# A change to a kernel

A Trainium2 kernel in Tile. Each change is traced through the code before it is run; then its result is given, and at the end why.

## The inputs

From the reference program:

~~~python
D_MODEL = 2048
BATCH = 1
SEQ = 256
DEPTH = 1
N_MIXERS = 2
HEAD_DIM = 128
GDN_QK_HEADS = D_MODEL // HEAD_DIM
GDN_V_HEADS = 2 * GDN_QK_HEADS
GDN_CONV = 4
GDN_CHUNK = 64
GDN_DQK = GDN_QK_HEADS * HEAD_DIM
GDN_DV = GDN_V_HEADS * HEAD_DIM
GDN_CONV_CH = 2 * GDN_DQK + GDN_DV
GDN_IN = GDN_CONV_CH + GDN_DV + 2 * GDN_V_HEADS
NSA_Q_HEADS = D_MODEL // HEAD_DIM
NSA_KV_HEADS = NSA_Q_HEADS // 4
NSA_GROUP = NSA_Q_HEADS // NSA_KV_HEADS
N_BRANCH = 3
CMP_LEN = 32
CMP_STRIDE = 16
SLC_LEN = 64
SLC_TOP = 16
WINDOW = 512
NSA_QBLOCK = 64
NSA_DQ = NSA_Q_HEADS * HEAD_DIM
NSA_DKV = NSA_KV_HEADS * HEAD_DIM
NSA_IN = NSA_DQ + 6 * NSA_DKV + NSA_Q_HEADS * N_BRANCH
_FF_RAW = -(-8 * D_MODEL // 3)
D_FF = -(-_FF_RAW // 256) * 256
ROPE_THETA = 10000.0
POS_OFFSET_MAX = 32768
LN_EPS = 1e-5
NORM_EPS = 1e-6
ALPHA_DN = (2 * DEPTH) ** 0.25
BETA_DN = (8 * DEPTH) ** -0.25
CHUNK = 64
CONV_WIDTH = D_MODEL
CONV_K = 3
SSM_WIDTH = D_MODEL // 2
SSM_GROUP = 16
SSM_STATE = 64
def setup_inputs(seed=0):
    out = dict(first_inputs(seed))
    for name, value in second_inputs(seed + 1).items():
        if name != "x":
            out[name + "_2"] = value
    return out
def setup_inputs(seed=0):
    import zlib
    import numpy as np
    out = dict(_drawn_inputs(seed))
    spreads = {}
    factors = {'mod_b': 4.884,
     'ln_b': 3.617,
     'gdn_norm_w': 3.353,
     'norm_g_2': 5.887,
     'a_re_2': 64.0,
     'a_im_2': 64.0,
     'log_dt_2': 64.0,
     'b_re_2': 64.0,
     'b_im_2': 64.0,
     'c_re_2': 64.0,
     'c_im_2': 64.0,
     'b_glu_2': 200.0,
     'final_g_2': 22.039,
     'd_skip_2': 4.817,
     'w_glu_2': 7.005,
     'w_out_b_2': 4.262}
    for name, (base, spread) in spreads.items():
        noise = np.random.default_rng([zlib.crc32(name.encode()), seed]).standard_normal(out[name].shape)
        drawn = base * np.exp(spread * noise) if base else spread * noise
        out[name] = __import__('jax').numpy.asarray(drawn.astype(out[name].dtype))
    for name, factor in factors.items():
        out[name] = (out[name] * factor).astype(out[name].dtype)
    return out
~~~

## The kernel

This version passes the check below. Parts that the changes do not touch are left out, as marked.

~~~python
import math
from contextlib import ExitStack
import numpy as np
import concourse.bass as bass
import concourse.tile as tile
from concourse import mybir
F32 = mybir.dt.float32
F32R = mybir.dt.float32r
I32 = mybir.dt.int32
AF = mybir.ActivationFunctionType
OP = mybir.AluOpType
T = 256
D = 2048
KD = D // 128
# ... lines 15 to 17 left out
HG = NV // NG
# ... lines 19 to 22 left out
LN_EPS = 1e-5
NORM_EPS = 1e-6
# ... lines 25 to 46 left out
FFN_KO = [("gu", f + h * KF) for f in range(KO // 2) for h in range(2)]
TWO_KO = [IN2["u"] + i for i in range(8)] + [IN2[n] + f for f in range(2) for n in ("v", "cg", "bg", "za")][:6]
def plan():
    units = []
    def add(blocks):
        for i in range(0, len(blocks), U):
            units.append(blocks[i:i + U])
    def outer(name, fts):
        for kt in range(KD):
            add([(name, kt, ft) for ft in fts])
    add([("gi", kt, ft) for kts in START_K for tiles in START for _, ft in tiles for kt in kts])
    add([("gi", kt, ft) for _, ft in REST for kt in range(KD)])
    for a in (0, 16):
        add([("go", kt, ft) for ft in range(KD) for kt in range(a, a + 16)])
    outer("gu", [ft for _, ft in FFN_KO])
    for g in range(2):
        f0 = KO // 2 if g == 0 else FG
        add([("gu", kt, f + h * KF) for f in range(f0, FG * (g + 1)) for h in range(2) for kt in range(KD)])
        add([("gd", kt, ft) for ft in range(KD) for kt in range(FG * g, FG * (g + 1))])
    outer("wi", TWO_KO)
    add([("wi", kt, IN2[n] + f) for f in range(1, 16) for n in ("v", "cg", "bg", "za")
         if IN2[n] + f not in TWO_KO for kt in range(KD)])
    add([b for f in range(8) for b in [("wg", kt, f) for kt in range(8)]
         + [("wi", kt, IN2["zb"] + f) for kt in range(KD)]])
    add([b for f in range(16) for b in [("wi", kt, IN2["ga"] + f) for kt in range(KD)]
         + [("wa", kt, f) for kt in range(16)] + [("wi", kt, IN2["gb"] + f) for kt in range(KD)]
         + [("wb", kt, f) for kt in range(8)]])
    add([("wo", kt, f) for f in range(16) for kt in range(16)])
    return units
def rsqrt(nc, pool, dst, src, n, name):
# ... lines 77 to 81 left out
    v.tensor_scalar(i, src.bitcast(I32), 1, None, op0=OP.logical_shift_right)
    v.tensor_scalar(y.bitcast(I32), i, -1.0, 1597463007.0, op0=OP.mult, op1=OP.add)
    v.tensor_scalar(h, src, -0.5, None, op0=OP.mult)
    for k in range(3):
        v.tensor_tensor(t, y, y, op=OP.mult)
        v.tensor_tensor(t, t, h, op=OP.mult)
        v.scalar_tensor_tensor(dst if k == 2 else y, t, 1.5, y, op0=OP.add, op1=OP.mult)
EXP_C = [1.0 / math.factorial(k) for k in range(9)]
def exp_exact(nc, pool, dst, src, like, name):
# ... lines 91 to 97 left out
    X, N, P, I = view(x), view(n), view(p), view(i)
    v.tensor_scalar(X, src, -87.0, 88.0, op0=OP.max, op1=OP.min)
# ... lines 100 to 108 left out
    v.tensor_scalar(I, I, 23, None, op0=OP.logical_shift_left)
    v.scalar_tensor_tensor(dst, P, 1.0, I.bitcast(F32), op0=OP.add, op1=OP.mult)
class Scratch:
    def __init__(self, tile_, first):
        self.t, self.i = tile_, first
    def tile(self, shape, dtype, name=None):
        v = self.t[:shape[0], self.i, :int(np.prod(shape[1:]))]
        self.i += 1
        return v if dtype == F32 else v.bitcast(dtype)
class Timed:
    def __init__(self, eng, name, K):
        self.eng, self.name, self.K = eng, name, K
    def __getattr__(self, fn):
        f = getattr(self.eng, fn)
        def call(*a, **k):
            f(*a, **k)
            return self.K.spent(self.name, fn, a, k)
        self.__dict__[fn] = call
        return call
class Engines:
    def __init__(self, nc, K):
# ... lines 130 to 137 stand in the diff
        self.nc = Engines(tc.nc, self)
        self.t = {n: 0.0 for n in ("tensor", "vector", "scalar", "gpsimd", "dma")}
        self.cur = None
        self.slots, self.slot_of, self.nslot = [0.0] * 5, {}, 0
        self.units = plan()
        self.off = np.cumsum([0] + [len(u) * 128 * 128 for u in self.units])
        pool = lambda **k: ctx.enter_context(tc.tile_pool(**k))
        self.const = pool(name="const", bufs=1)
        self.wpool = pool(name="wpool", bufs=1)
        self.big = pool(name="big", bufs=1)
        self.psum = pool(name="psum", bufs=1, space=bass.MemoryType.PSUM)
        self.dram = pool(name="dram", bufs=1, space=bass.MemoryType.DRAM)
        self.PF, self.RAW, self.WB = 8, 6, 5
        self.loaded = self.split_done = 0
        self.raw, self.hl = {}, {}
        self.u, self.b = -1, 0
        self.gens = []
        self.flags, self.released, self.there = {}, {}, {}
        self.m_open = []
        self.nfront = 0
        self.alive = {}
    def load_to(self, n):
        n = min(n, len(self.units))
        while self.loaded < n:
# ... lines 162 to 165 left out
            src = bass.AP(tensor=w.tensor, offset=w.offset + int(self.off[u]),
                          ap=[[nb * 128, 128], [1, nb * 128]])
            self.nc.sync.dma_start(r[:, :nb].rearrange("p b f -> p (b f)"), src)
            self.raw[u] = r
            self.loaded += 1
    def split_to(self, n):
        n = min(n, len(self.units))
        while self.split_done < n:
# ... lines 174 to 180 left out
            now, c = self.t["tensor"], nb * 128
            vec = max(now, self.t["vector"]) + 0.13 + c * 0.00105
            eng = self.nc.vector if vec <= max(now, self.t["gpsimd"]) + 0.12 + c * 0.0022 else self.nc.gpsimd
            eng.tensor_tensor(l[:, :nb], r[:, :nb], h[:, :nb].bitcast(F32), op=OP.subtract)
# ... lines 185 to 199 left out
    def mm3(self, ps, key, xh, xl, start, stop):
        h, l = self.block(key)
        t = self.nc.tensor
        t.matmul(ps, lhsT=h, rhs=xh, start=start, stop=False, skip_group_check=True)
        t.matmul(ps, lhsT=h, rhs=xl, start=False, stop=False, skip_group_check=True)
        t.matmul(ps, lhsT=l, rhs=xh, start=False, stop=stop, skip_group_check=True)
    def job(self, ps, name, ft, kts, xh, xl, clear=True):
        for i, kt in enumerate(kts):
            self.mm3(ps, (name, kt, ft), xh(kt), xl(kt), clear and i == 0, i == len(kts) - 1)
    def spent(self, name, fn, a, k):
        t = self.t
        out = a[0] if a else k.get("out")
        n = int(np.prod(out.shape[1:]))
        names = [x.tensor.name for x in a + tuple(k.values()) if hasattr(x, "tensor")]
        after = max([self.there.get(x, 0.0) for x in names[name == "tensor":]])
# ... lines 215 to 218 left out
        else:
            if name == "tensor":
                rhs = k.get("rhs", out)
# ... lines 222 to 230 left out
            t[name] = max(after, t[name]) + c
            end = t[name] + lat
            for x in names:
                if x in self.slot_of:
                    self.slots[self.slot_of[x]] = max(self.slots[self.slot_of[x]], end)
        self.there[out.tensor.name] = end
# ... lines 237 to 246 stand in the diff
        now = t["tensor"]
# ... lines 248 to 254 stand in the diff
                except StopIteration:
                    if self.gens.index(s) < self.nfront:
                        self.nfront -= 1
                    self.gens.remove(s)
                    break
                finally:
                    self.cur = None
                if c is None:
                    break
    def idle(self, done, what):
        n = 0
        while not done():
            t0, g0 = dict(self.t), len(self.gens)
            self.step()
            if self.t == t0 and len(self.gens) == g0:
                self.t["tensor"] += 0.3
            n += 1
            assert n < 20000, (what, [s.gen.__name__ for s in self.gens])
    def drain(self):
        self.idle(lambda: all(s.low for s in self.gens), "drain")
    def at(self, t):
        self.cur.ready = max(self.cur.ready, t)
    def ahead(self, dst, src, eng=None):
        r = self.cur.ready
        t = (eng or self.nc.sync).dma_start(dst, src)
        self.cur.ready = r
        return t
    def get(self, tag, n):
        while self.alive.get(tag, 0) >= n:
            yield None
        self.alive[tag] = self.alive.get(tag, 0) + 1
        rel = self.released.setdefault(tag, [0.0] * n)
        t = rel.pop(0)
        if self.cur and t > self.cur.ready:
            self.at(t)
            yield 1
    def put(self, tag, k=1):
        self.alive[tag] -= k
        self.released[tag] += [self.cur.ready if self.cur else self.t["tensor"]] * k
    def flag(self, key):
        self.flags[key] = self.cur.ready if self.cur else self.t["tensor"]
    def wait(self, *keys):
        while not all(k in self.flags for k in keys):
            yield None
        t = max([self.flags[k] for k in keys], default=0.0)
        if t > self.cur.ready:
            self.at(t)
            yield 1
    def need(self, *keys):
        self.idle(lambda: all(k in self.flags for k in keys), keys)
        self.t["tensor"] = max(self.t["tensor"], *[self.flags[k] for k in keys])
    def ps_m(self, shape=(128, 2, T), name="psm", readers=1):
# ... lines 307 to 309 left out
        self.m_open.append([readers])
# ... lines 311 to 314 left out
    def ps_s(self, shape=(128, 512), name="pss"):
        p = self.psum.tile(list(shape), F32, tag="s", name=name, bufs=5)
        self.slot_of = {n: i for n, i in self.slot_of.items() if i != self.nslot % 5}
        self.slot_of[p[:].tensor.name] = self.nslot % 5
        self.nslot += 1
        return p
# ... lines 321 to 323 left out
    def constants(self):
        nc, A, c = self.nc, self.A, self.const
        def get(name, shape, eng=None):
            t = c.tile(shape, F32, name="c_" + name)
            (eng or nc.scalar).dma_start(t[:], A[name])
            return t
        self.cvec = get("cvec", [128, KD])
        self.modb = get("modb", [128, 6, KD])
        self.ident = get("ident", [128, 128])
        self.mask = get("mask", [128, 128])
        nc.vector.tensor_scalar(self.mask[:], self.mask[:], 8192.0, -8192.0, op0=OP.mult, op1=OP.add)
        self.convw = get("convw", [128, 64, 4])
        self.small = get("small", [128, 1])
# ... lines 337 to 340 left out
        self.lng = get("lng", [128, 2, KD])
        self.lnb = get("lnb", [128, 2, KD])
        self.gains = get("gains", [128, 2, KD])
        self.convw2 = get("convw2", [128, 16, 3])
        self.s5d = get("s5d", [128, 8])
        self.bglu = get("bglu", [128, 8])
        nc.vector.tensor_scalar(self.bglu[:], self.bglu[:], 0.5, None, op0=OP.mult)
# ... lines 348 to 354 stand in the diff
        nc.scalar.activation(self.cond[:], self.cvec[:], AF.Silu)
        self.modv = c.tile([128, 6, KD], F32, name="modv")
        nc.vector.tensor_scalar(self.modb[:, 1], self.modb[:, 1], 1.0, None, op0=OP.add)
        nc.vector.tensor_scalar(self.modb[:, 2], self.modb[:, 2], 1.0, None, op0=OP.add)
        nc.vector.tensor_scalar(self.modb[:, 4], self.modb[:, 4], 1.0, None, op0=OP.add)
        nc.vector.tensor_scalar(self.modb[:, 5], self.modb[:, 5], 1.0, None, op0=OP.add)
    def modulate(self, sp):
# ... lines 362 to 364 left out
        def load(i):
            kt, q = divmod(i, 4)
            if kt < KD:
                m = sp.tile([128, 4, 256], F32, tag="mod", name="mod", bufs=9)
                mods[i] = m, self.ahead(m[:], self.A["moda"][kt, :, 4 * q:4 * q + 4])
                if q == 3:
                    xs[kt] = sp.tile([128, T], F32, tag="x", name="x", bufs=3)
                    self.ahead(xs[kt][:], self.A["xt"][:, kt])
# ... lines 373 to 375 left out
        for kt in range(KD):
            two = [sp.tile([128, 256], F32, tag="two", name="two", bufs=4) for _ in range(2)]
            acc = [sp.tile([128, 256], F32, tag="acc", name="acc", bufs=4) for _ in range(2)]
            for q in range(4):
                m, t = mods.pop(4 * kt + q)
                self.at(t)
                yield 1
                load(4 * kt + q + 6)
# ... lines 384 to 394 left out
            x = xs.pop(kt)
            g.tensor_tensor(two[0][:], two[0][:], acc[1][:], op=OP.add)
            yield 1
            ps = self.ps_s((128, 2, 128))
            for s in range(2):
                for i, a in enumerate((acc[0], two[0])):
                    nc.tensor.matmul(ps[:, s], lhsT=a[:, 128 * s:128 * s + 128], rhs=self.ones[:],
                                     start=i == 0, stop=i == 1, skip_group_check=True)
            mv = self.modv
            for s in (1, 0):
                v.tensor_tensor(mv[:, s, kt:kt + 1], ps[:, 1 - s, 0:1], self.modb[:, s, kt:kt + 1], op=OP.add)
            sc, sh = mv[:, 1, kt:kt + 1], mv[:, 0, kt:kt + 1]
            nc.scalar.activation(self.hk(kt), x[:], AF.Identity, bias=sh, scale=sc)
            hf = sp.tile([128, T], F32, tag="hf", name="hf", bufs=2)
            v.tensor_scalar(hf[:], x[:], sc, sh, op0=OP.mult, op1=OP.add)
            v.tensor_tensor(self.lk(kt), hf[:], self.hk(kt).bitcast(F32), op=OP.subtract)
            self.flag(("h", kt))
            yield 1
    def gather(self, tiles, dst, ps, ent, first, last):
        if first:
            self.nc.scalar.activation(dst, ps, AF.Copy)
        else:
            self.nc.vector.tensor_tensor(dst, ps, dst, op=OP.add)
        self.ps_done(ent)
        if last:
            for i, (kind, ft) in enumerate(tiles):
                self.front(self.consumer(kind, ft, dst[:, i], None))
            yield 1
    def gdn(self):
        nc, tc = self.nc, self.tc
        self.acts("x")
        hk, lk = self.hk, self.lk
# ... lines 427 to 435 left out
        for g in list(range(ZLEAD)) + [NG - 1]:
            self.hold("og", OGB)
            self.og[g] = self.ogp.tile([128, HG, T], F32, tag="og", name="og", bufs=OGB)
        for tiles in START:
            kind, ft = tiles[0]
            if kind == "ba":
                self.place.append(self.og[NG - 1][:, 0:1])
            elif kind == "z":
                g, i = divmod(ft - 64, HG)
                self.place.append(self.og[g][:, i:i + 2])
            else:
                i = ft % 16
                self.hold("qk", QKB)
                self.qk[i] = self.qkp.tile([128, 2, T], F32, tag="qk", name="qk", bufs=QKB)
                self.place.append(self.qk[i][:])
        start = tc.tile_pool(name="start", bufs=1)
        sp = start.__enter__()
        self.load_to(2)
        self.add(self.modulate(sp))
        for n, kts in enumerate(START_K):
            self.need(*[("h", kt) for kt in kts])
            if n == len(START_K) - 1:
                exp_exact(nc, sp, self.nal, self.nal, ([128, NV], lambda t: t[:]), "e2")
# ... lines 459 to 461 left out
                self.gp = gctx.enter_context(tc.tile_pool(name="gdn", bufs=1))
                self.add(self.gemv((2, 3, 4, 5)), low=True)
# ... lines 464 to 467 left out
                self.add(self.g_solve(), free=True)
            for tiles, dst in zip(START, self.place):
                ps = self.ps_m()
                for i, (kind, ft) in enumerate(tiles):
                    self.job(ps[:, i], "gi", ft, kts, hk, lk, i == 0)
                self.front(self.gather(tiles, dst, ps[:, :len(tiles)], self.m_open[-1], n == 0,
# ... lines 474 to 478 left out
    def hold(self, tag, n):
        for _ in self.get(tag, n):
# ... lines 481 to 509 left out
    def conv_v(self, ps, ent, ft):
# ... lines 511 to 516 left out
        yield from self.wait("gates")
# ... lines 518 to 533 left out
        while g not in self.og:
# ... lines 535 to 594 left out
    def g_decay(self, g):
        nc = self.nc
        yield from self.wait("rows", ("kq", g - 1) if g else "rows")
        E = self.gp.tile([128, HG, 2, 128], F32, tag="E", name="E")
        b = self.bgd
        src = bass.AP(tensor=b.tensor, offset=b[:].offset + HG * g * T, ap=[[0, 128], [1, HG * T]])
# ... lines 601 to 613 left out
    def g_kq(self, g):
# ... lines 615 to 617 left out
        yield from self.wait(*[(k, q0 + i) for k in "kq" for i in range(2)])
        yield from self.get("cols", 5)
        yield from self.get("sq", 1)
        sq = self.gp.tile([128, 2, 2, T], F32, tag="sq", name="sq")
# ... lines 622 to 635 left out
        yield from self.wait("gates")
        cl = self.gp.tile([128, 4, HG, 2], F32, tag="cl", name="cl", bufs=5)
        hs = slice(HG * g, HG * g + HG)
        for s in range(2):
            rk = r[:, s, 0, :, None].to_broadcast([128, 2, 2])
# ... lines 641 to 660 left out
        EB = self.gp.tile([128, HG, 2, 128], F32, tag="sq", name="EB")
# ... lines 662 to 664 left out
        yield from self.wait(("E", g))
# ... lines 666 to 702 left out
    def g_solve(self):
# ... lines 704 to 722 left out
        for g in range(NG):
# ... lines 724 to 728 left out
            yield from self.wait(("kq", g))
# ... lines 730 to 753 left out
    def relayout(self, g):
        yield from self.get("TT", 1)
        TT = self.gp.tile([128, 8, 64], F32, tag="TT", name="TT")
        for b in range(2):
            src = bass.AP(tensor=self.xd.tensor, offset=self.xd[:].offset + b * 4096,
# ... lines 759 to 763 left out
    def g_chain(self, g):
# ... lines 765 to 767 left out
        yield from self.wait(("solve", g), ("chain", g - 1) if g else ("solve", g), *[("v", h) for h in hs])
# ... lines 769 to 777 left out
        for s in range(2):
            rr = [self.bv[h][:, s] for h in hs]
# ... lines 780 to 831 left out
        sq = gp.tile([128, 2, HG, 128], F32, tag="sq", name="osq")
# ... lines 833 to 837 left out
        f = gp.tile([128, 2, HG], F32, tag="of", name="of")
# ... lines 839 to 852 left out
        yield from self.wait(*[("z", h) for h in hs])
        og = self.og[g]
        for i0 in range(0, HG, 2):
            p = self.ps_s((128, 2, T))
# ... lines 857 to 863 left out
        self.put("cols")
        self.flag(("chain", g))
    def gemv(self, vecs, chunk=256, kb=2):
# ... lines 867 to 869 left out
        jobs = [(vec, c, k) for vec in vecs for c in range(D // chunk) for k in range(0, KD, kb)]
        raws = {}
        def load(i):
            if i < len(jobs):
                vec, c, k = jobs[i]
                r = pool.tile([128, kb, chunk], F32, tag="mraw", name="mraw", bufs=4)
                w = slice(c * chunk, (c + 1) * chunk)
# ... lines 877 to 879 left out
        for i, (vec, c, k) in enumerate(jobs):
            load(i + 2)
            r, t = raws.pop(i)
            if k == 0:
                acc, acc2 = [pool.tile([128, chunk], F32, tag="macc", name="macc", bufs=2) for _ in range(2)]
# ... lines 885 to 897 left out
            p = self.ps_s((128, n, 128))
            for j in range(n):
                nc.tensor.matmul(p[:, j], lhsT=acc[:, j * 128:(j + 1) * 128], rhs=self.ones[:],
                                 start=True, stop=True)
            w = slice(n * c, n * c + n)
            v.tensor_tensor(self.modv[:, vec, w], p[:, :, 0], self.modb[:, vec, w], op=OP.add)
            if c == D // chunk - 1:
                self.flag(("mod", vec))
    def gdn_out(self):
# ... lines 907 to 909 left out
        self.need(("mod", 2))
        def split(g, h, l):
            nc.scalar.activation(h[:], self.og[g][:], AF.Copy)
            v.tensor_tensor(l[:], self.og[g][:], h[:].bitcast(F32), op=OP.subtract)
            self.put("og")
            del self.og[g]
        def evict(half, f, ps, ent):
            r = self.rk(f)
            v.scalar_tensor_tensor(r, ps, self.modv[:, 2, f:f + 1], r, op0=OP.mult, op1=OP.add)
            self.ps_done(ent)
            self.flag(("r", half, f))
# ... lines 921 to 923 left out
        def fetch(q):
            yield from self.get("og", OGB)
# ... lines 926 to 930 left out
            self.flag(("x", q))
            yield 1
        for half in range(2):
# ... lines 934 to 936 left out
            else:
                self.need(("chain", NG - 1))
# ... lines 939 to 943 left out
                self.front(self.centre(pp, 0, [("r", 1, f) for f in range(8)]))
            for g in range(4):
                self.need(("chain", 4 * half + g))
# ... lines 947 to 950 left out
            for f in range(KD):
# ... lines 952 to 954 left out
                if half == 0:
                    self.need(("x", f // 4))
                self.front(evict(half, f, ps[:, 0], self.m_open[-1]))
        self.need(("mod", 3), ("mod", 4))
# ... lines 959 to 963 left out
        self.hq, self.lq = [[self.big.tile([128, 4, T], F32R, tag="act%s%d" % (p, q), name=name + p)
                             for q in range(4)] for p in "hl"]
    def hk(self, k):
        return self.hq[k // 4][:, k % 4]
    def lk(self, k):
        return self.lq[k // 4][:, k % 4]
# ... lines 970 to 990 stand in the diff
        yield from self.wait(("mid", which))
# ... lines 992 to 1052 stand in the diff
        nc, tc = self.nc, self.tc
        v = nc.vector
        with tc.tile_pool(name="ffn", bufs=1) as fp:
# ... lines 1056 to 1068 stand in the diff
            ah = fp.tile([128, FG, T], F32R, name="ah")
            al = fp.tile([128, FG, T], F32R, name="al")
            def act(f, ps, ent):
                yield from self.get("sg", 3)
                sg = fp.tile([128, T], F32, tag="sg", name="sg", bufs=3)
                nc.scalar.activation(sg[:], ps[:, 0], AF.Silu)
                v.tensor_tensor(sg[:], sg[:], ps[:, 1], op=OP.mult)
# ... lines 1076 to 1079 left out
                self.put("sg")
                self.flag(("act", f))
                yield 1
            def down(half, f, ps, ent):
                r = self.rk(f)
                v.scalar_tensor_tensor(r, ps, self.modv[:, 5, f:f + 1], r, op0=OP.mult, op1=OP.add)
                self.ps_done(ent)
                self.flag(("d", half, f))
# ... lines 1088 to 1090 left out
            for f, (ps, ent) in enumerate(first):
                self.front(act(f, ps, ent))
            self.add(self.s5_setup(fp))
            for g in range(2):
                for f in range(KO // 2 if g == 0 else FG, FG * (g + 1)):
                    ps = self.ps_m()
                    for h in range(2):
                        self.job(ps[:, h], "gu", f + h * KF, range(KD), self.hk, self.lk)
                    self.front(act(f, ps, self.m_open[-1]))
                self.need(*[("act", f) for f in range(FG * g, FG * (g + 1))])
                self.need(("mod", 5))
                if g:
                    self.front(self.centre(fp, 1, [("d", 1, f) for f in range(8)]))
                for f in range(KD):
# ... lines 1105 to 1107 left out
                    self.front(down(g, f, ps[:, 0], self.m_open[-1]))
            self.drain()
    def s5_setup(self, pool):
# ... lines 1111 to 1113 left out
        col = lambda name: pool.tile([128, 32], F32, tag="s5" + name, name="s5" + name)
# ... lines 1115 to 1121 left out
        are, aim = prm[:, 0], prm[:, 1]
# ... lines 1123 to 1131 left out
        TH, N, CK, SK = [new()[:, :].rearrange("p (j k) -> p j k", k=8) for _ in range(4)]
# ... lines 1133 to 1166 left out
        for part in range(2):
# ... lines 1168 to 1174 left out
            for h in range(2):
                w = slice(64 * h, 64 * h + 64)
# ... lines 1177 to 1179 left out
            for f4 in range(2):
                p = self.ps_s((128, 4, 128))
# ... lines 1182 to 1208 left out
    def s5_scan(self, pool):
# ... lines 1210 to 1216 left out
        for part in range(2):
            t = pool.tile([128, 4, T], F32, tag="tab", name="btf", bufs=4)
            tf = t[:].rearrange("p a b -> p (a b)")
            nc.sync.dma_start(tf, self.s5bt[part].rearrange("p f c -> p (f c)"))
            hf = bth[:, part].rearrange("p f c -> p (f c)")
            nc.scalar.activation(hf, tf, AF.Copy)
            v.tensor_tensor(btl[:, part].rearrange("p f c -> p (f c)"), tf, hf.bitcast(F32), op=OP.subtract)
        self.bth, self.btl, self.CZ = bth, btl, CZ
        self.tab, self.py = {}, {}
        def table(q):
            self.tab[q] = []
            for i in range(2):
                t = pool.tile([128, 4, T], F32, tag="tab", name="tab", bufs=4)
                nc.sync.dma_start(t[:], self.s5tab[q, i])
                self.tab[q].append(t)
        table(0)
        yield 1
        for f in range(8):
            yield from self.wait(("u", f), *([("y", f - 1)] if f > 1 else []))
            if f + 1 < 8:
                yield from self.wait(*([("y", f - 1)] if f else []))
                table(f + 1)
            for r in range(4):
                self.add(self.s5_tile(pool, f, r))
                yield from self.wait(("s5", 4 * f + r - 1) if f or r else ("u", f))
    def s5_tile(self, pool, f, r):
# ... lines 1243 to 1245 left out
        rows = slice(32 * r, 32 * r + 32)
        C, S = [t[:, r] for t in self.tab[f]]
        p = self.ps_s((128, 2, T))
        for part in range(2):
            h, l = self.bth[rows, part, f], self.btl[rows, part, f]
            for i, (w, x) in enumerate(((h, self.uh), (h, self.ul), (l, self.uh))):
                nc.tensor.matmul(p[:, part], lhsT=w, rhs=x[rows, f], start=i == 0 and part == 0, stop=i == 2,
                                 skip_group_check=True)
        yield from self.get("sx", 2)
# ... lines 1255 to 1266 left out
        self.flag(("s5", j))
# ... lines 1268 to 1274 left out
        if r == 0:
            self.py[f] = self.ps_s((128, T))
# ... lines 1277 to 1279 left out
        if r < 3:
            self.put("sx")
# ... lines 1282 to 1286 left out
        nc.scalar.activation(t1, u, AF.Square)
# ... lines 1288 to 1291 left out
        self.put("sx")
        self.flag(("y", f))
        yield 1
    def second(self, out):
# ... lines 1296 to 1301 left out
        self.ul = tp.tile([128, 8, T], F32R, tag="ul", name="ul")
        sp_ = tc.tile_pool(name="s5", bufs=1)
        sp = sp_.__enter__()
        self.uf = sp.tile([128, 8, T], F32, name="uf")
        rr = tp.tile([128, T], F32, name="rr")
        planes = self.scales(1, LN_EPS)
# ... lines 1308 to 1348 stand in the diff
            v.tensor_tensor(self.uf[:, w], ps, self.bcast(rr, 2, T), op=OP.mult)
            ent[0] = 0
            nc.scalar.activation(self.uh[:, w], self.uf[:, w], AF.Copy)
            v.tensor_tensor(self.ul[:, w], self.uf[:, w], self.uh[:, w].bitcast(F32), op=OP.subtract)
            self.flag(("u", f))
            self.flag(("u", f + 1))
            yield 1
        def scaled(gen, f, ps, ent):
            yield from self.get("scl", 2)
            t = sp.tile([128, 2, T], F32, tag="glu", name="scl", bufs=2)
            v.tensor_tensor(t[:], ps, self.bcast(rr, 2, T), op=OP.mult)
            ent[0] = 0
            yield 1
            yield from gen(f, t, [0])
            self.put("scl")
        def conv_in(f, ps, ent):
            yield from self.get("pc", 2)
            p = sp.tile([128, T], F32, tag="cp", name="cp", bufs=2)
# ... lines 1367 to 1375 left out
            self.put("pc")
            self.flag(("cv", f))
            yield 1
        def conv_gate(f, ps, ent):
            yield from self.wait(("cv", f))
            yield from self.get("sz", 2)
            sz = sp.tile([128, T], F32, tag="sz", name="sz", bufs=2)
# ... lines 1383 to 1388 left out
            self.put("sz")
            self.flag(("ya", f))
            yield 1
        for i, (ps, ent) in enumerate(first):
            if i < 4:
                self.front(take_u(2 * i, ps[:], ent))
            else:
# ... lines 1396 to 1402 stand in the diff
                    continue
                ps = self.ps_m()
                for h in range(2):
                    self.job(ps[:, h], "wi", IN2[names[h]] + f, range(KD), hk, lk)
                self.front((conv_in if w == 0 else conv_gate)(f, ps, self.m_open[-1]))
        self.need(*[("y", f) for f in range(8)])
        ybh = sp.tile([128, 8, T], F32R, tag="bth", name="ybh")
        ybl = sp.tile([128, 8, T], F32R, tag="btl", name="ybl")
        for q in range(2):
            w = slice(4 * q, 4 * q + 4)
# ... lines 1413 to 1417 left out
        def glu(f, ps, ent):
            t = sp.tile([128, 2, T], F32, tag="glu", name="glu", bufs=2)
# ... lines 1420 to 1428 left out
            self.flag(("y2", f))
            yield 1
        for f in range(8):
            ps = self.ps_m()
            self.job(ps[:, 0], "wg", f, range(8), lambda k: ybh[:, k], lambda k: ybl[:, k])
            self.job(ps[:, 1], "wi", IN2["zb"] + f, range(KD), hk, lk)
            self.front(glu(f, ps, self.m_open[-1]))
        self.need(*[("ya", f) for f in range(16)], *[("y2", f) for f in range(8)])
        self.drain()
        sp_.__exit__(None, None, None)
        with tc.tile_pool(name="last", bufs=1) as lp:
            yah = lp.tile([128, KD, T], F32R, name="yah")
            yal = lp.tile([128, KD, T], F32R, name="yal")
            mh = lp.tile([128, KD, T], F32R, name="mh")
            ml = lp.tile([128, KD, T], F32R, name="ml")
            for q in range(4):
                w = slice(4 * q, 4 * q + 4)
# ... lines 1446 to 1448 left out
            def gated(f, w, ps, ent):
                yield from self.get("gt", 3)
                t = lp.tile([128, T], F32, tag="gt", name="gt", bufs=3)
# ... lines 1452 to 1462 left out
                self.put("gt", 2)
                self.flag(("m", f))
                yield 1
            for f in range(16):
                ps = self.ps_m()
                self.job(ps[:, 0], "wi", IN2["ga"] + f, range(KD), hk, lk)
                self.job(ps[:, 1], "wa", f, range(16), lambda k: yah[:, k], lambda k: yal[:, k])
                self.front(gated(f, 0, ps, self.m_open[-1]))
                ps = self.ps_m()
                self.job(ps[:, 0], "wi", IN2["gb"] + f, range(KD), hk, lk)
                self.job(ps[:, 1], "wb", f, range(8), lambda k: y2h[:, k], lambda k: y2l[:, k])
# ... lines 1474 to 1480 stand in the diff
                self.ps_done(ent)
                yield from self.tile_sums(lp, 2, f, mean=False)
                nc.scalar.activation(r, r, AF.Copy, scale=self.gains[:, 1, f:f + 1])
            for f in range(16):
                ps = self.ps_m()
                self.job(ps[:, 0], "wo", f, range(16), lambda k: mh[:, k], lambda k: ml[:, k])
                self.front(last(f, ps[:, 0], self.m_open[-1]))
            self.drain()
            b = self.scales(2, NORM_EPS)
            rr = lp.tile([128, T], F32, name="rl")
            nc.scalar.activation(rr[:], b[:, 0], AF.Copy)
            for q in range(4):
                r = self.r[q]
                if q == 1:
                    nc.gpsimd.tensor_tensor(r[:], r[:], self.bcast(rr, 4, T), op=OP.mult)
# ... lines 1496 to 1500 left out
def emit(tc, A, out, stop=None, dbg=None):
    nc = tc.nc
    with ExitStack() as ctx:
        ctx.enter_context(tc.manual_schedule())
        K = Kernel(ctx, tc, A, stop, dbg)
        K.gvp = ctx.enter_context(tc.tile_pool(name="gvp", bufs=1))
        K.cpool = ctx.enter_context(tc.tile_pool(name="cpool", bufs=2))
        K.ogp = ctx.enter_context(tc.tile_pool(name="ogp", bufs=1))
# ... lines 1509 to 1528 left out
def blocks_of(inp):
    src = {n: np.asarray(inp[k])[0] for n, k in
           (("gi", "gdn_w_in"), ("go", "gdn_w_out"), ("gu", "ffn_w_gu"), ("gd", "ffn_w_down"), ("wi", "w_in_2"),
            ("wg", "w_glu_2"), ("wa", "w_out_a_2"), ("wb", "w_out_b_2"), ("wo", "w_o_2"))}
    units = plan()
    n = sum(len(u) for u in units)
    flat = np.empty(n * 128 * 128, np.float32)
    o = 0
    for u in units:
        view = flat[o:o + len(u) * 16384].reshape(128, len(u), 128)
        for i, (name, kt, ft) in enumerate(u):
            w = src[name][kt * 128:(kt + 1) * 128, ft * 128:(ft + 1) * 128]
# ... lines 1541 to 1547 left out
def arrays(inp):
# ... lines 1549 to 1554 left out
    a["modb4"] = np.ascontiguousarray(g["mod_w"][0].reshape(KD, 128, 6, D)[:, :, 2:].transpose(2, 1, 0, 3))
# ... lines 1556 to 1599 left out
~~~

## The check

Each version is built for the chip and then run in the instruction-level simulator with its race detector on. The run must end, and the outputs must be finite and agree with the reference within bounds. A version can fail by a data race, a semaphore race, a deadlock, NaN or inf, wrong values, a read of memory that it has not written, or a refusal by the build. The simulator fills memory that was never written with NaN and refuses most reads of bytes that still belong to an earlier tile. Tile gives a tile its slot at its first write; tiles of one tag take their slots in the order in which the code first writes them, while other ready work may be reordered; a deadlock over slots is found when the kernel is built. The race detector takes semaphore waits and drains, with what follows from them, as order. Queue order serves between TensorE's matmuls and transposes, except in the row-tile case below; on another engine it does not order a compute instruction's write after an earlier compute instruction's read, whatever the distance. It also counts as data races, when nothing orders them, two engines on one PSUM bank and 32-partition quadrant, reads included; two matmuls from different row tiles of one tiling mode into one bank and quadrant; and two Pool instructions in which different Q7 cores both read or both write the same 16 partitions, the cores being counted from each operand's start partition. A wait on an engine's compute instruction covers its earlier compute instructions. Most reads of SBUF or PSUM bytes last written under another tensor's name are refused, padding included.

## Change 1, to the kernel above

~~~diff
--- before.py
+++ after.py
@@ -130,8 +130,8 @@
         for n in ("tensor", "vector", "scalar", "gpsimd", "sync"):
             setattr(self, n, Timed(getattr(nc, n), n, K))
 class Side:
-    def __init__(self, gen, low, t, free=False):
-        self.gen, self.low, self.ready, self.free = gen, low, t, free
+    def __init__(self, gen, low, t, free=False, ps=True):
+        self.gen, self.low, self.ready, self.free, self.ps = gen, low, t, free, ps
 class Kernel:
     def __init__(self, ctx, tc, A, stop=None, dbg=None):
         self.ctx, self.tc, self.A, self.stop, self.dbg = ctx, tc, A, stop, dbg or {}
@@ -237,10 +237,10 @@
         if self.cur:
             self.cur.ready = max(self.cur.ready, end)
         return end
-    def add(self, gen, low=False, free=False):
-        self.gens.append(Side(gen, low, self.t["tensor"], free))
-    def front(self, gen):
-        self.gens.insert(self.nfront, Side(gen, False, self.t["tensor"]))
+    def add(self, gen, low=False, free=False, ps=True):
+        self.gens.append(Side(gen, low, self.t["tensor"], free, ps))
+    def front(self, gen, ps=True):
+        self.gens.insert(self.nfront, Side(gen, False, self.t["tensor"], False, ps))
         self.nfront += 1
     def step(self, lag=2.0):
         t = self.t
@@ -248,7 +248,7 @@
         for s in list(self.gens):
             lim = now + (1.0 if s.low else lag)
             while s.ready <= now and (s.free or t["vector"] <= lim and (s.low or t["scalar"] <= lim)
-                                      and max(self.slots[(self.nslot + i) % 5] for i in range(2)) <= now):
+                                      and (not s.ps or max(self.slots[(self.nslot + i) % 5] for i in range(2)) <= now)):
                 self.cur = s
                 try:
                     c = next(s.gen)
@@ -348,7 +348,6 @@
         self.s5r = c.tile([128, 32], F32, name="s5r")
         self.s5tab = self.dram.tile([8, 2, 128, 4, T], F32, name="s5tab")
         self.s5bt = self.dram.tile([2, 128, 8, 128], F32, name="s5bt")
-        self.sums = c.tile([128, 4], F32, name="sums")
         self.ones = c.tile([128, 128], F32, name="ones")
         nc.vector.memset(self.ones[:], 1.0)
         self.cond = c.tile([128, KD], F32, name="cond")
@@ -970,21 +969,26 @@
     def rk(self, k):
         return self.r[k // 4][:, k % 4]
     def centre(self, pool, which, keys):
-        yield from self.wait(*keys)
         nc = self.nc
-        nc.vector.memset(self.sums[:], 0.0)
+        self.tot = pool.tile([128, 2, T], F32, tag="tot", name="tot")
+        self.mid = pool.tile([128, T], F32, tag="mid", name="mid")
+        tot = self.tot[:, 0]
+        for k in range(1, 8):
+            yield from self.wait(keys[k - 1], keys[k])
+            nc.gpsimd.tensor_tensor(tot, self.rk(0) if k == 1 else tot, self.rk(k), op=OP.add)
+        yield 1
         p = self.ps_s((128, T))
-        for k in range(8):
-            nc.tensor.matmul(p[:], lhsT=self.ones[:], rhs=self.rk(k), start=k == 0, stop=k == 7)
-        self.mid = pool.tile([128, T], F32, tag="mid", name="mid")
+        nc.tensor.matmul(p[:], lhsT=self.ones[:], rhs=tot, start=True, stop=True)
         nc.scalar.activation(self.mid[:], p[:], AF.Copy, scale=2.0 / D)
+        yield 1
+        nc.vector.scalar_tensor_tensor(tot, self.mid[:], -8.0, tot, op0=OP.mult, op1=OP.add)
+        nc.gpsimd.memset(self.tot[:, 1], 0.0)
         self.flag(("mid", which))
-        yield 1
         for q, eng in enumerate((nc.vector, nc.gpsimd)):
             eng.tensor_tensor(self.r[q][:], self.r[q][:], self.bcast(self.mid, 4, T), op=OP.subtract)
         yield 1
         for k in range(8):
-            yield from self.tile_sums(pool, which, k)
+            yield from self.tile_sums(pool, which, k, False)
     def centred(self, pool, which, k):
         if k < 8:
             return
@@ -992,61 +996,70 @@
         self.nc.vector.tensor_tensor(self.rk(k), self.rk(k), self.mid[:], op=OP.subtract)
         yield from self.tile_sums(pool, which, k)
     def tile_sums(self, pool, which, k, mean=True):
-        nc = self.nc
+        eng = self.nc.vector if k == KD - 1 else self.nc.gpsimd
+        if mean:
+            eng.tensor_tensor(self.tot[:, 0], self.tot[:, 0], self.rk(k), op=OP.add)
         yield from self.get("sqt", 2)
         sq = pool.tile([128, T], F32, tag="sqt", name="sqt", bufs=2)
-        nc.scalar.activation(sq[:], self.rk(k), AF.Square)
-        yield 1
+        self.nc.scalar.activation(sq[:], self.rk(k), AF.Square)
+        yield 1
+        eng.tensor_tensor(self.tot[:, 1], self.tot[:, 1], sq[:], op=OP.add)
+        self.put("sqt")
+        self.flag(("sum", which, k))
+        yield 1
+    def columns(self, n):
         p = self.ps_s((128, 4))
-        for i in range(0 if mean else 2, 4):
-            src = (self.rk(k), sq[:])[i // 2]
-            nc.tensor.matmul(p[:, i:i + 1], lhsT=src[:, i % 2 * 128:i % 2 * 128 + 128], rhs=self.ones[:, 0:1],
-                             start=i == (0 if mean else 2), stop=i == 3, skip_group_check=True)
-        self.put("sqt")
-        w = slice(0 if mean else 2, 4)
-        nc.vector.tensor_tensor(self.sums[:, w], self.sums[:, w], p[:, w], op=OP.add)
-        self.flag(("sum", which, k))
-        yield 1
-    def scales(self, which, eps, dst=None):
+        for i in range(4 - n, 4):
+            self.nc.tensor.matmul(p[:, i:i + 1], lhsT=self.tot[:, i // 2, i % 2 * 128:i % 2 * 128 + 128],
+                                  rhs=self.ones[:, 0:1], start=i == 4 - n, stop=i == 3, skip_group_check=True)
+        return p
+    def scales(self, which, eps):
+        self.need(*[("sum", which, k) for k in range(KD)])
+        p = self.columns(4 if which < 2 else 2)
+        b = self.ps_s((128, 2, T))
+        for _ in self.factors(which, eps, p, b):
+            pass
+        return b
+    def factors(self, which, eps, sums, b):
         nc = self.nc
         v = nc.vector
         n = 4 if which < 2 else 2
-        if which < 3:
-            self.need(*[("sum", which, k) for k in range(KD)])
         c = self.cpool.tile([128, 4], F32, tag="ncol", name="ncol")
         r = self.cpool.tile([128, 4], F32, tag="nrs", name="nrs")
-        v.tensor_scalar(c[:, 2:4], self.sums[:, 2:4], 1.0 / D, eps, op0=OP.mult, op1=OP.add)
+        v.tensor_scalar(c[:, 2:4], sums[:, 2:4], 1.0 / D, eps, op0=OP.mult, op1=OP.add)
         if n == 4:
-            v.tensor_scalar(c[:, 0:2], self.sums[:, 0:2], 1.0 / D, None, op0=OP.mult)
+            v.tensor_scalar(c[:, 0:2], sums[:, 0:2], 1.0 / D, None, op0=OP.mult)
             v.tensor_tensor(r[:, 2:4], c[:, 0:2], c[:, 0:2], op=OP.mult)
             v.tensor_tensor(c[:, 2:4], c[:, 2:4], r[:, 2:4], op=OP.subtract)
         rsqrt(nc, self.cpool, r[:, 0:2], c[:, 2:4], 2, "rn")
         if n == 4:
             v.tensor_tensor(r[:, 2:4], c[:, 0:2], r[:, 0:2], op=OP.mult)
-        b = self.ps_s((128, 2, T)) if dst is None else dst
+        yield 1
         for i in range(n):
             nc.tensor.transpose(b[:, i // 2, i % 2 * 128:i % 2 * 128 + 128],
                                 r[:, i:i + 1].to_broadcast([128, 128]), self.ident[:])
-        return b
+        yield 1
     def normalize(self, k, which, b):
         r = self.rk(k)
         self.nc.vector.tensor_tensor(r, r, b[:, 0], op=OP.mult)
         self.nc.vector.tensor_tensor(r, r, b[:, 1], op=OP.subtract)
+        yield 1
         self.nc.scalar.activation(r, r, AF.Identity, scale=self.lng[:, which, k:k + 1],
                                   bias=self.lnb[:, which, k:k + 1])
-    def outer(self, name, fts, prep, hooks={}):
+    def outer(self, name, fts, prep):
         ko = [self.ps_m(readers=2) for _ in range(3)] + [self.ps_s((128, 2, T)) for _ in range(4)]
-        prep(0)
-        prep(1)
+        def later(k):
+            while k > 2 and (name, k - 3) not in self.flags:
+                yield None
+            yield from prep(k)
+        for k in range(KD):
+            self.front(later(k), ps=False)
         for kt in range(KD):
-            for k in (2 * kt + 2, 2 * kt + 3):
-                if k < KD:
-                    prep(k)
-            if kt in hooks:
-                hooks[kt]()
+            self.need((name, kt))
             for i in range(KO):
                 self.mm3(ko[i // 2][:, i % 2], (name, kt, fts[i]), self.hk(kt), self.lk(kt),
                          kt == 0 and i % 2 == 0, kt == KD - 1)
+            self.flag((name, "used", kt))
         ent = self.m_open[-3:] + [[2] for _ in range(4)]
         return list(zip(ko, ent))
     def ffn(self):
@@ -1056,13 +1069,18 @@
             self.acts("f")
             planes = self.scales(0, LN_EPS)
             def prep(k):
-                self.normalize(k, 0, planes)
+                yield from self.normalize(k, 0, planes)
+                yield 1
+                yield from self.get("hf", 2)
                 r = self.rk(k)
                 s, b = self.modv[:, 4, k:k + 1], self.modv[:, 3, k:k + 1]
                 nc.scalar.activation(self.hk(k), r, AF.Identity, bias=b, scale=s)
                 hf = fp.tile([128, T], F32, tag="hf", name="hf", bufs=2)
                 v.tensor_scalar(hf[:], r, s, b, op0=OP.mult, op1=OP.add)
+                yield 1
                 v.tensor_tensor(self.lk(k), hf[:], self.hk(k).bitcast(F32), op=OP.subtract)
+                self.put("hf")
+                self.flag(("gu", k))
             first = self.outer("gu", [ft for _, ft in FFN_KO], prep)
             for q in range(4):
                 v.tensor_scalar(self.r[q][:], self.r[q][:], ALPHA, None, op0=OP.mult)
@@ -1308,41 +1326,41 @@
         def operand(k, t):
             s = self.gains[:, 0, k:k + 1]
             nc.scalar.activation(self.hk(k), t, AF.Copy, scale=s)
+            yield 1
             v.scalar_tensor_tensor(self.lk(k), t, s, self.hk(k).bitcast(F32), op0=OP.mult, op1=OP.subtract)
         def prep(k):
-            self.normalize(k, 1, planes)
-            operand(k, self.rk(k))
-        hold = {}
-        def square(q):
-            def run():
-                if q == 0:
-                    hold["p"] = self.ps_s((128, 2, T))
-                p = hold["p"]
-                s4 = sp.tile([128, 4, T], F32, tag="tab", name="sq4", bufs=4)
-                nc.scalar.activation(s4[:], self.r[q][:], AF.Square)
-                for i in range(4):
-                    for s in range(2):
-                        nc.tensor.matmul(p[:, 0, s:s + 1], lhsT=s4[:, i, s * 128:(s + 1) * 128],
-                                         rhs=self.ones[:, 0:1], start=q == 0 and i == 0 and s == 0,
-                                         stop=q == 3 and i == 3, skip_group_check=True)
-            return run
+            yield from self.normalize(k, 1, planes)
+            yield 1
+            yield from operand(k, self.rk(k))
+            self.flag(("wi", k))
         def factors():
-            p = hold["p"]
-            v.tensor_copy(self.sums[:, 2:4], p[:, 0, 0:2])
-            self.scales(3, NORM_EPS, p[:])
+            self.tot = sp.tile([128, 2, T], F32, tag="glu", name="tot3", bufs=2)
+            nc.gpsimd.memset(self.tot[:, 1], 0.0)
+            yield from self.wait(*[("wi", k) for k in range(KD)])
+            for k in range(KD):
+                yield from self.tile_sums(sp, 3, k, False)
+            yield 1
+            p = self.ps_s((128, 2, T))
+            for i in range(2):
+                nc.tensor.matmul(p[:, 1, 2 + i:3 + i], lhsT=self.tot[:, 1, 128 * i:128 * i + 128],
+                                 rhs=self.ones[:, 0:1], start=i == 0, stop=i == 1, skip_group_check=True)
+            yield 1
+            yield from self.factors(3, NORM_EPS, p[:, 1], p)
             nc.scalar.activation(rr[:], p[:, 0], AF.Copy)
-        def rebuild(q):
-            def run():
-                for k in range(4 * q, 4 * q + 4):
-                    t = sp.tile([128, T], F32, tag="cp", name="hf", bufs=2)
-                    v.tensor_tensor(t[:], self.rk(k), rr[:], op=OP.mult)
-                    operand(k, t[:])
-            return run
-        hooks = {8 + q: square(q) for q in range(4)}
-        hooks[12] = factors
-        hooks.update({13 + q: rebuild(q) for q in range(3)})
-        first = self.outer("wi", TWO_KO, prep, hooks)
-        rebuild(3)()
+            self.flag("rr")
+        def rebuild(k):
+            yield from self.wait("rr", ("wi", "used", k // 4 * 4 + 3))
+            yield from self.get("pc", 2)
+            t = sp.tile([128, T], F32, tag="cp", name="hf", bufs=2)
+            v.tensor_tensor(t[:], self.rk(k), rr[:], op=OP.mult)
+            yield 1
+            yield from operand(k, t[:])
+            self.put("pc")
+            self.flag(("s", k))
+        self.add(factors(), ps=False)
+        for k in range(KD):
+            self.front(rebuild(k), ps=False)
+        first = self.outer("wi", TWO_KO, prep)
         self.ya = [self.ogp.tile([128, 4, T], F32, tag="og", name="ya", bufs=OGB) for _ in range(4)]
         def take_u(f, ps, ent):
             w = slice(f, f + 2)
@@ -1396,7 +1414,10 @@
                 f, w = divmod(i - 4, 2)
                 self.front(scaled(conv_in if w == 0 else conv_gate, f, ps[:], ent))
         self.add(self.s5_scan(sp))
-        hk, lk = self.hk, self.lk
+        def hk(k):
+            self.need(("s", k))
+            return self.hk(k)
+        lk = self.lk
         for f in range(1, 16):
             for w, names in enumerate((("v", "cg"), ("bg", "za"))):
                 if IN2[names[0]] + f in TWO_KO:
@@ -1474,7 +1495,8 @@
                 self.front(gated(f, 1, ps, self.m_open[-1]))
             self.need(*[("m", f) for f in range(16)])
             self.drain()
-            v.memset(self.sums[:], 0.0)
+            self.tot = lp.tile([128, 2, T], F32, name="tot")
+            nc.gpsimd.memset(self.tot[:, 1], 0.0)
             def last(f, ps, ent):
                 r = self.rk(f)
                 v.tensor_tensor(r, ps, r, op=OP.add)
~~~

### Trace

**Step 1. The diff, hunk by hunk.**
- `Side`, `add`, `front`, `step`: a `ps` flag lets a generator skip the wait for free "s" slots during emission.
- `constants`: `sums` is removed.
- `centre`: new SBUF tile `tot` [128,2,T], tag "tot"; GpSimd adds; one matmul into an "s" tile.
- `tile_sums`: adds into `tot`, no PSUM.
- `columns`, `scales`, `factors`: sums are read from a PSUM tile `p`; `b` is taken before `factors`.
- `normalize`, both `prep`, `operand`: become generators.
- `outer`: fronts `later(k)`, needs `(name, kt)`, flags `(name,"used",kt)`.
- ffn `prep`: get/put on "hf".
- `second`: `factors()` with `tot3` in tag "glu" (bufs=2) and an "s" tile; `rebuild(k)` in tag "cp".
- `hk` needs `("s",k)`.
- Last pool: a tile named "tot", plane 1 zeroed.

**Step 2. `centre` values.** `tot` = rk0+…+rk7 per partition, with k=1 reading `rk(0)`, so plane 0 is written before it is read. `mid` = (sum over partitions)·2/2048, the mean of 1024 values. `tot − 8·mid` equals the per-partition sum of the eight centred tiles. Tiles 0–7 use `mean=False`; tiles 8–15 add themselves after centring. The total is the old `sums[:, 0:2]` before the partition sum.

**Step 3. Is plane 1 zero before its first add?** The memset precedes `flag(("mid", which))`, and `centred` waits on that flag. The GpSimd adds precede the in-place centring in emission, and the accesses go through tile dependencies. All GpSimd operands are SBUF and start at partition 0, so each Q7 core keeps its own 16 partitions. `wait(keys[k-1], keys[k])` covers every tile read.

**Step 4. `columns`.** `start=i == 4 - n` marks the first matmul only. The Trainium skill, PSUM — Partial Sum Buffer, states that first_mm clears the bank's bits and later matmuls overwrite where bits are clear; the columns are disjoint. For n=2, columns 2 and 3 use `tot[:, 1]` only, and `factors` reads `sums[:, 2:4]` only. The unwritten plane 0 of the last-pool `tot` is never read. Each `tensor_scalar` takes one PSUM input, legal on VectorE.

**Step 5. Pool lifetime of `tot`.** `centre(fp, 1, …)` puts `tot` in the ffn pool. `scales(1, LN_EPS)` reads it in `second`. Does the ffn pool close first? As printed, `self.drain()` is the last line inside `with tc.tile_pool(name="ffn", bufs=1) as fp:`, followed by `def s5_setup`. `second` is a separate method that opens its own pools and then calls `planes = self.scales(1, LN_EPS)`. `ffn` is not a generator and no call of `second` stands inside the block. The old `sums` lived in `self.const`, which lasts for the whole kernel; that protection is gone. The new `columns(4)` reads `self.tot` after `fp` has exited. The same question holds for `centre(pp, 0, …)` and `scales(0)` at the top of `ffn`; the lines that open and close `pp` are left out.

**Step 6. What follows from that read?** `drain` ends once all non-low generators finish, so every add into `tot` is emitted inside the pool. The four matmuls in `columns` come afterwards, on a tile of an exited pool. Under `tc.manual_schedule()` emission order holds. Between the exit and the read, the printed code declares `ul`, `uf` and `rr` but writes none of them; lines 1296–1301 are left out. `acts` writes nothing that is printed. The low `gemv` generator has finished, since `("mod", 5)` was needed. The bytes would therefore still hold `tot`'s data at that read. The remaining danger is a later write to the same bytes, for example `tot3`, `sqt`, `cp` tiles in `sp`, and `ul`. These follow `planes` through data: prep needs `planes`, which needs the matmuls. Among these the exception is the `tot3` memset, which has no data dependence on `planes`. Whether a release counts a reader traced after the pool exit, the Trainium skill does not say. A refusal, a race and a clean run all remain open here.

**Step 7. Tag "s" (5 slots) in the ffn `outer`.** Allocation order with counter n: `p` n, `b` n+1, four ko tiles n+2…n+5. The fifth slot reuses `p`'s, whose readers are all emitted in `factors`. `b` stays for all preps. No generator there takes "s" until `s5_setup`, added after `outer`.

**Step 8. Tag "s" in `second`.** `p` n, `planes` n+1, ko n+2…n+5, the `factors()` tile n+6. That one needs a slot, and only `planes` can free it. It is taken after `wait(("wi",k))` for all 16 k, so every read of `planes` is emitted earlier. The ko tiles were first written at kt=0, before. Five tiles are live at most.

**Step 9. `later(k)` progress.** k=0,1,2 start at once; k=3 needs `(name,0)`; k=15 needs `(name,12)`. With `ps=False` the slot test is skipped, and `idle` advances time. "hf" get/put pair up around `hf`. A tag "hf" in `modulate` uses no counter. `self.acts("f")` stands before these preps. The `ALPHA` scaling of `r` follows `outer`, after `need(("gu",15))`.

**Step 10. `factors()` bank use.** Sums go to `p[:,1,2:4]`, 2 KiB tile, one bank. VectorE reads them, rsqrt follows, the two transposes write `p[:,0]` after `r`, and ScalarE copies `p[:,0]` after them. Each engine change lies on a data chain. n=2 for which=3, so plane 1 is not overwritten. Squares are taken of the normalized `rk`, as before.

**Step 11. `rebuild(k)` against readers of `hk`.** It overwrites `hk(k)` and `lk(k)` after `("wi","used", k//4*4+3)`: k=0 after kt=3, k=9 after kt=11, k=15 after kt=15. Outer matmuls thus all read the unscaled operand, matching `take_u` and `scaled`. Later jobs call `hk(kt)`, which needs `("s",k)`, flagged after both writes; `xh(kt)` is evaluated before `xl(kt)`, and both before `mm3` emits.

**Step 12. Can `need(("s",k))` stall?** `factors()` may finish after `outer`, when `take_u` is fronted. `take_u` and `scaled` read `rr` with no printed wait on "rr". Are they emitted before `rr` is written? All preps chain three at a time and end early, about kt 8–12 by the model. Then 16 `tile_sums` follow, alternating on two "sqt" counts, sequential in one generator: each about 0.5 µs ScalarE plus 0.7 µs GpSimd, near 20 µs. One kt is 14×3 matmuls, roughly 5–9 µs. Preps at about 4 µs per three tiles end near 25 µs, so `rr` is written near 55 µs, against about 80 µs or more for `outer`. The order rests on this estimate and on the left-out lines 1349–1350 region, where a wait may not exist; the margin favours `rr` first.

**Step 13. Tags "glu" and "cp".** `tot3` takes one of two "glu" slots; its last read precedes "rr", hence the `scl` tiles. `rebuild` and `conv_in` share the "pc" counter of 2.

**Step 14. Space.** `tot` adds 2 KiB per partition in three pools; "sqt" adds 2 KiB in `sp`. The totals cannot be formed.

**Step 15. Weighing.** Values, PSUM flags and slots close. The printed lines show one fault on every schedule: `columns(4)` reads `self.tot`, owned by the ffn pool, after that pool has exited. It is met while the kernel is traced, ahead of the timing-dependent `rr` order. Step 6 found the bytes probably intact, so a pass is possible if the builder tolerates the access. A use of a released tile is most likely refused at build, and that is the forecast.

Verdict before the run: the build refuses it (chance of passing: 40 in 100).

### Result

The version passed the check.

## Why change 1 passed

A near version deadlocked:

~~~text
DeadlockException: Deadlock detected!
Tile cp_27793 (needed by I-27794, InstActivation from kernel.py::124) is waiting for a slot of tag 'cp' (without tag= or offset=, a tile's tag is its name) of pool 's5' (bufs=2); all of that tag's slots are held by hf_27789, hf_27791.
Tile tab_27844 (needed by I-27845, InstDMACopy from kernel.py::124) is waiting for a slot of tag 'tab' (without tag= or offset=, a tile's tag is its name) of pool 's5' (bufs=4); all of that tag's slots are held by btf_27803, btf_27807, tab_27811, tab_27813.
If the tiles on a line above must be live at the same time, raise bufs= for their tag or give some of them another tag.
[cut]
~~~

From that version to this one (the hunks that bear on the fault; 6 others are left out):

~~~diff
--- before.py
+++ after.py
@@ -1324,33 +1335,30 @@
             self.flag(("wi", k))
         def factors():
+            self.tot = sp.tile([128, 2, T], F32, tag="glu", name="tot3", bufs=2)
+            nc.gpsimd.memset(self.tot[:, 1], 0.0)
             yield from self.wait(*[("wi", k) for k in range(KD)])
+            for k in range(KD):
+                yield from self.tile_sums(sp, 3, k, False)
+            yield 1
             p = self.ps_s((128, 2, T))
-            for q in range(4):
-                s4 = sp.tile([128, 4, T], F32, tag="tab", name="sq4", bufs=4)
-                nc.scalar.activation(s4[:], self.r[q][:], AF.Square)
-                yield 1
-                for i in range(4):
-                    for s in range(2):
-                        nc.tensor.matmul(p[:, 0, s:s + 1], lhsT=s4[:, i, s * 128:(s + 1) * 128],
-                                         rhs=self.ones[:, 0:1], start=q == 0 and i == 0 and s == 0,
-                                         stop=q == 3 and i == 3, skip_group_check=True)
-                yield 1
-            v.tensor_copy(self.sums[:, 2:4], p[:, 0, 0:2])
-            yield 1
-            yield from self.factors(3, NORM_EPS, p)
+            for i in range(2):
+                nc.tensor.matmul(p[:, 1, 2 + i:3 + i], lhsT=self.tot[:, 1, 128 * i:128 * i + 128],
+                                 rhs=self.ones[:, 0:1], start=i == 0, stop=i == 1, skip_group_check=True)
+            yield 1
+            yield from self.factors(3, NORM_EPS, p[:, 1], p)
             nc.scalar.activation(rr[:], p[:, 0], AF.Copy)
             self.flag("rr")
         def rebuild(k):
             yield from self.wait("rr", ("wi", "used", k // 4 * 4 + 3))
-            yield from self.get("hf", 2)
+            yield from self.get("pc", 2)
             t = sp.tile([128, T], F32, tag="cp", name="hf", bufs=2)
             v.tensor_tensor(t[:], self.rk(k), rr[:], op=OP.mult)
             yield 1
             yield from operand(k, t[:])
-            self.put("hf")
+            self.put("pc")
             self.flag(("s", k))
         self.add(factors(), ps=False)
         for k in range(KD):
-            self.add(rebuild(k), ps=False)
+            self.front(rebuild(k), ps=False)
         first = self.outer("wi", TWO_KO, prep)
         self.ya = [self.ogp.tile([128, 4, T], F32, tag="og", name="ya", bufs=OGB) for _ in range(4)]
~~~

The tightest place is tag "cp", which has two slots and two users: `rebuild`'s tile `hf` and `conv_in`'s tile `cp`. In the kernel before the change, `rebuild` had no `yield`, so each `hf` had its readers emitted before another tile of the tag. Now it yields between `v.tensor_tensor(t[:], self.rk(k), rr[:], ...)` and the reads in `operand`.

The rule comes from the message: a tile cannot get its first write while other tiles hold all slots of its tag. The code keeps it with `yield from self.get("pc", 2)` in `rebuild`, the counter that `conv_in` takes, and `self.put("pc")` after both reads.

The near version counted with `self.get("hf", 2)`, so `conv_in` found "pc" free while hf_27789 and hf_27791 held both slots. I-27794, the activation that needs cp_27793, waited for a slot. The numbers 27789 to 27794 leave room only for the two `hf` tiles, their two writes, `cp` and this activation, so it was emitted ahead of the ScalarE reads of `hf` in `operand` that had to run before a slot came free. The 'tab' line is likely a consequence, since `btf` is read by a ScalarE copy emitted later. Tile found this while building, so no program existed. No run of the move from `self.add` to `self.front` alone is shown.

Two risks remain in the passing version. `columns` reads `self.tot` after the ffn pool exits, and `take_u` reads `rr` without `wait("rr")`. The simulator accepted both; no run on a chip is shown.

The trace in hindsight. Step 15 went wrong: "A use of a released tile is most likely refused at build". Step 5 read the code correctly, but no printed rule, skill page or message names that refusal, and step 6 had left it open. It assumed that leaving the `with` block ends the tile for the builder. The check refuses reads by who last wrote the bytes, and step 6 had found no printed write between the exit and `columns`. How the `tot3` memset is kept off those bytes is not printed.

Step 13 saw the shared "pc" counter but not the deadlock it prevents.

Step 12 blamed left-out lines, yet the head of `take_u` is printed and has no wait. Its 25 µs plus 20 µs gives 45, and it does not account for the further 10 µs in its 55. Its two figures for the end of the preps also disagree: 25 µs at 5–9 µs per kt is about kt 3–5, not kt 8–12.

Step 7's "No generator there takes "s"" overlooks `gemv`, which calls `ps_s`; `("mod", 5)` is needed only later. The tile that reuses `p`'s slot is the sixth.

To carry over. When straight-line code becomes a generator that yields between a tile's write and its reads, check that every generator using that pool tag takes the same get/put counter, with a limit equal to `bufs`, or that the tile's readers are otherwise emitted before another tile of the tag needs its slot. Forecast a refusal by the build only from a rule that is stated.
